# A change to a kernel

A Trainium2 kernel in Tile. Each change is traced through the code before it is run; then its result is given, and at the end why.

## The inputs

From the reference program:

~~~python
D_MODEL = 1024
BATCH = 1
SEQ = 1024
DEPTH = 1
DEC_BATCH = 1
DEC_SEQ = 32
PAST_LEN = 512
CHUNK = 64
Q_BLOCK = 128
PLE_DIM = 256
EPS = 1e-6
A_HEADS = D_MODEL // 128
A_DIM = 64
A_VDIM = 2 * A_DIM
R_HEADS = D_MODEL // 128
R_DK = 64
R_DV = 128
ROPE_BASE = 10000.0
D_FF = -(-8 * D_MODEL // (3 * 256)) * 256
IN_WIDTHS = (
    A_HEADS * 2 * A_DIM,
    A_HEADS * 2 * A_DIM,
    A_HEADS * A_VDIM,
    R_HEADS * R_DK,
    R_HEADS * R_DK,
    R_HEADS * R_DV,
    R_HEADS * R_DV,
    D_MODEL,
    D_MODEL,
)
IN_WIDTH = sum(IN_WIDTHS)
kernel_name = "diffattn_retention_gated_stream_step"
_drawn_inputs = setup_inputs
def setup_inputs(seed: int = 0) -> dict:
    key = jax.random.key(seed)
    ks = jax.random.split(key, 24)
    f32 = jnp.float32
    def nrm(k, shape, s):
        return jax.random.normal(k, shape, f32) * s
    def gain(k, shape):
        return 1.0 + 0.02 * jax.random.normal(k, shape, f32)
    return {
        "x_prompt": nrm(ks[0], (BATCH, SEQ, D_MODEL), 1.0),
        "x_sample": nrm(ks[1], (DEC_BATCH, DEC_SEQ, D_MODEL), 1.0),
        "cache_attn_k": nrm(ks[2], (DEPTH, DEC_BATCH, PAST_LEN, A_HEADS, 2 * A_DIM), 1.0),
        "cache_attn_v": nrm(ks[3], (DEPTH, DEC_BATCH, PAST_LEN, A_HEADS, A_VDIM), 1.0),
        "state_ret": nrm(ks[4], (DEPTH, DEC_BATCH, R_HEADS, R_DK, R_DV), 0.5),
        "p_prompt": nrm(ks[5], (DEPTH, BATCH, SEQ, PLE_DIM), 1.0),
        "p_sample": nrm(ks[6], (DEPTH, DEC_BATCH, DEC_SEQ, PLE_DIM), 1.0),
        "w_in": nrm(ks[7], (DEPTH, D_MODEL, IN_WIDTH), D_MODEL ** -0.5),
        "g_mix_norm": gain(ks[8], (DEPTH, D_MODEL)),
        "g_q_norm": gain(ks[9], (DEPTH, A_DIM)),
        "g_k_norm": gain(ks[10], (DEPTH, A_DIM)),
        "lam_q": nrm(ks[11], (DEPTH, 2, A_DIM), 0.1),
        "lam_k": nrm(ks[12], (DEPTH, 2, A_DIM), 0.1),
        "g_sub_norm": gain(ks[13], (DEPTH, A_VDIM)),
        "g_ret_norm": gain(ks[14], (DEPTH, R_HEADS, R_DV)),
        "w_o": nrm(ks[15], (DEPTH, D_MODEL, D_MODEL), D_MODEL ** -0.5),
        "g_ffn_norm": gain(ks[16], (DEPTH, D_MODEL)),
        "w_ff_gate": nrm(ks[17], (DEPTH, D_MODEL, D_FF), D_MODEL ** -0.5),
        "w_ff_up": nrm(ks[18], (DEPTH, D_MODEL, D_FF), D_MODEL ** -0.5),
        "w_ff_down": nrm(ks[19], (DEPTH, D_FF, D_MODEL), D_FF ** -0.5),
        "g_ple_norm": gain(ks[20], (DEPTH, D_MODEL)),
        "w_ple": nrm(ks[21], (DEPTH, PLE_DIM, D_MODEL), PLE_DIM ** -0.5),
        "w_ple_gate": nrm(ks[22], (DEPTH, D_MODEL, D_MODEL), D_MODEL ** -0.5),
    }
def setup_inputs(seed=0):
    import zlib
    import numpy as np
    out = dict(_drawn_inputs(seed))
    spreads = {}
    factors = {'g_q_norm': 6.523,
     'lam_k': 8.0,
     'g_sub_norm': 6.88,
     'g_ret_norm': 8.0,
     'g_ffn_norm': 4.478,
     'g_ple_norm': 8.0}
    for name, (base, spread) in spreads.items():
        noise = np.random.default_rng([zlib.crc32(name.encode()), seed]).standard_normal(out[name].shape)
        drawn = base * np.exp(spread * noise) if base else spread * noise
        out[name] = __import__('jax').numpy.asarray(drawn.astype(out[name].dtype))
    for name, factor in factors.items():
        out[name] = (out[name] * factor).astype(out[name].dtype)
    return out
~~~

## The kernel

This version passes the check below. Parts that the changes do not touch are left out, as marked.

~~~python
import math
from contextlib import ExitStack
import numpy as np
import concourse.bass as bass
import concourse.bass_isa as bass_isa
import concourse.tile as tile
from concourse import mybir
from concourse._compat import with_exitstack
F32 = mybir.dt.float32
F16 = mybir.dt.float16
BF16 = mybir.dt.bfloat16
I32 = mybir.dt.int32
# ... lines 13 to 17 left out
P = 128
D = 1024
KD = D // P
T = 1056
TP = 1024
TS = 32
NT = 9
H = 8
# ... lines 26 to 28 left out
CH = 352
NCH = 3
NW = 4
WIDTH = (352, 352, 176, 176)
# ... lines 33 to 36 left out
NEG = -3.0e38
# ... lines 38 to 52 stand in the diff
def DM(mb):
    return {"D": mb * 2.9}
def X(us):
    return {"D": us}
def xbar(tiles):
    return 1.15 + 0.006 * tiles
def landed(tiles):
    return ("delay", 1.3 + 0.02 * tiles)
def either(*ds):
    out = {}
    for d in ds:
# ... lines 64 to 71 stand in the diff
        self.ready, self.n, self.now = [], 0, 0.0
    def add(self, gen, prio=0, at=None):
        self.n += 1
        self._step([gen, prio, self.n, self.now if at is None else at, None, False], None)
    def _step(self, c, value):
        while True:
# ... lines 78 to 83 left out
            if isinstance(spec, dict):
                if c[5] and "M" not in spec:
                    c[3] += LAT
                elif "M" in spec and not c[5]:
                    c[3] += MARGIN
# ... lines 89 to 91 left out
            kind, key = spec
            if kind == "get":
                pool = self.buffers[key]
                if not pool:
                    self.waiting[key].append(c)
# ... lines 97 to 100 left out
            elif kind == "put":
                if self.waiting[key]:
                    w = self.waiting[key].pop(0)
# ... lines 104 to 107 left out
                else:
                    self.buffers[key].append(c[3])
            elif kind == "later":
                self.add(iter_later(*key), c[1], c[3])
            elif kind == "set":
                self.events[key] = c[3]
                t = c[3]
                for w in self.sleepers.pop(key, []):
# ... lines 116 to 118 left out
            elif kind == "prio":
                c[1] = key
            elif kind == "delay":
                c[3] += key
            elif kind == "wait":
                if key not in self.events:
                    self.sleepers.setdefault(key, []).append(c)
                    return
                c[3] = max(c[3], self.events[key])
    def run(self):
        while self.ready:
            best = None
# ... lines 131 to 142 stand in the diff
def iter_later(key, us):
    yield ("delay", us)
    yield ("put", key)
def drain(gen):
    spec = next(gen, None)
    while spec is not None:
        try:
            spec = gen.send(next(iter(spec)) if isinstance(spec, dict) else None)
# ... lines 151 to 153 left out
def kernel_body(
# ... lines 155 to 166 left out
    ckT: bass.AP,
    cv: bass.AP,
# ... lines 169 to 179 left out
):
    nc = tc.nc
    DT = tc.tile_pool
# ... lines 183 to 187 left out
    mix_d = dram.tile([H, P, 2, T], F16, name="mix_d")
# ... lines 189 to 191 left out
    def p2of(out, src, n, tag, norm=False):
        c = sm(n, tag + "c")
        yield V(n)
        nc.vector.tensor_scalar(out=c, in0=src, scalar1=1e-6 if tag == "gn" else 1e-36 if norm else 1e-18,
# ... lines 196 to 213 left out
    mixun = const.tile([P, H], F32, name="mixun")
# ... lines 215 to 221 left out
    def spread_max(amax, n, tag, at_bank=None):
        if at_bank is None:
            yield ("wait", "id")
        key, pool = at_bank or ("o", ps_o)
        yield ("get", key)
# ... lines 227 to 233 stand in the diff
            row = mc[0:1]
# ... lines 235 to 241 left out
    def weight_scale(amax, n, gi, tag, pool=True, norm=False, total=False, at_bank=None):
        p2 = sm(n, tag + "p2", 3)
        if total:
            if at_bank is None:
                yield ("wait", "id")
            key, psum = at_bank or ("o", ps_o)
            yield ("get", key)
            yield M(0.06)
            ps = psum.tile([P, 512], F32, tag=key, name="mt")[:, 0:1]
            nc.tensor.matmul(out=ps, lhsT=ones16, rhs=amax, start=True, stop=True)
            yield ("delay", 0.3 if at_bank else 0.0)
            yield from p2of(p2, ps, n, tag, norm)
            yield ("put", key)
        elif pool:
            yield G(0, 0.1)
# ... lines 257 to 287 left out
    def norm_steps(acc, dg, tag, split, late=0, W=CH):
# ... lines 289 to 315 left out
    def square_sum(pool, xf, k0, k1, acc, W=CH):
        for k in range(k0, k1):
            sq = acc if k == 0 else pool.tile([P, W], F32, tag="sq", name="sq")
            nc.scalar.activation(sq, xf(k), AF.Square)
# ... lines 320 to 325 stand in the diff
    def load_block_steps(src, w, b, gi, tag, rowf, out, tail=False, due=None, late=None, hold=None):
        yield ("get", "st")
        st = stage()[:, 0:KD * 256].rearrange("p (k c) -> p k c", k=KD)
        if due == 0:
            if b:
                yield ("wait", "wl0")
            for q in range(4):
                yield DM(0.25)
                nc.sync.dma_start(out=st[:, 2 * q:2 * q + 2], in_=src[:, 2 * q:2 * q + 2])
            yield ("set", "wl%d" % b)
        else:
            yield DM(1.0)
            nc.sync.dma_start(out=st, in_=src)
            yield ("delay", 3.0)
        norm = rowf is None and not tail
        am4 = sm(4, "wam4", 3)
        am8 = sm(8, "wam8%d" % b, 1) if rowf is not None else None
        for q in range(4):
# ... lines 344 to 346 left out
            if norm:
                if q % 2:
                    yield S(1024, 0.24)
# ... lines 350 to 356 stand in the diff
                nc.vector.tensor_reduce(out=am8[:, 2 * q:2 * q + 2], in_=sq, axis=AX.X, op=ALU.max, apply_absolute_value=True)
# ... lines 358 to 364 left out
        else:
            nc.vector.tensor_reduce(out=am, in_=am4 if rowf is None else am8, axis=AX.X, op=ALU.max)
        s, d = yield from weight_scale(am, 1, gi, tag + str(b), tail, norm, norm)
# ... lines 368 to 412 left out
    with ExitStack() as pa:
# ... lines 414 to 499 left out
        def const_b():
            yield ("wait", ("n", 0))
            yield ("get", "th")
            yield ("get", "z")
            rows_sb = wk.tile([P, 3, P], F32, tag="th", name="th").rearrange("p a c -> p (a c)")
# ... lines 505 to 509 left out
            yield ("delay", 2.0)
# ... lines 511 to 516 left out
            nc.vector.tensor_reduce(out=gam, in_=rows_sb[:, 0:256].rearrange("p (a c) -> p a c", a=2),
                                    axis=AX.X, op=ALU.max, apply_absolute_value=True)
# ... lines 519 to 533 left out
            yield V(2)
# ... lines 535 to 546 stand in the diff
            nc.scalar.activation(le, ls, AF.Exp)
# ... lines 548 to 568 left out
            yield ("put", "th")
            yield ("put", "z")
            yield ("set", "const")
        def norm_x(i):
# ... lines 573 to 582 left out
            yield ("get", "xc")
# ... lines 584 to 586 left out
            yield ("delay", 3.0)
# ... lines 588 to 601 left out
            if i == 0:
                yield ("set", ("n", 0))
            if i == 0:
                yield ("wait", "id")
            for b in range(2):
# ... lines 607 to 611 left out
                if b:
                    yield ("put", "xc")
                    xdone.append(i)
                    if len(xdone) == NT:
# ... lines 616 to 624 stand in the diff
        def project(w, ps, i, s):
            t0 = i * P
            if i < NT - 1:
                for k in range(KD):
# ... lines 629 to 632 left out
                    xhi = xh[:, k, 0, t0:t0 + P]
                    nc.tensor.matmul(out=ps, lhsT=xhi, rhs=w[:, k, 0], start=(k == 0), stop=False)
                    nc.tensor.matmul(out=ps, lhsT=xhi, rhs=w[:, k, 1], start=False, stop=False)
                    nc.tensor.matmul(out=ps, lhsT=xh[:, k, 1, t0:t0 + P], rhs=w[:, k, 0], start=False, stop=(k == KD - 1))
# ... lines 637 to 646 left out
        def fold(i, ps):
            if i < NT - 1:
                return ps, "pj"
            yield ("get", "su")
            yield S(P)
# ... lines 652 to 658 stand in the diff
                nc.tensor.transpose(out=ps[:, g * P:g * P + P], in_=suz[:, g], identity=id32)
# ... lines 660 to 666 stand in the diff
            return r
        def prep_head_a(h, w, e):
# ... lines 669 to 671 left out
            if h > 1:
# ... lines 673 to 680 stand in the diff
            nc.vector.tensor_scalar(out=do_p, in0=dA[1], scalar1=lun, scalar2=_f(2.0 ** 20), op0=ALU.mult, op1=ALU.mult)
# ... lines 682 to 684 left out
            yield ("set", ("pa", h))
        def cache_steps(h, dA, e):
# ... lines 687 to 697 stand in the diff
            sq = pp_.tile([P, 1024], F32, tag="p", name="csq").bitcast(BF16)
            for m, (n, src) in enumerate(((1024, st[:, 0:1024]), (512, st[:, 1024:1536]))):
                yield ("prio", 2 if due - at[0] > FAR else -2)
                yield S(n, 0.24)
                nc.scalar.activation(sq[:, 0:n], src, AF.Square, accum_out=am[:, m:m + 1])
            yield ("put", "p")
            yield ("get", "o")
            yield M(0.06)
# ... lines 706 to 712 stand in the diff
            nc.vector.scalar_tensor_tensor(out=ar[:, 1:2], in0=dv, scalar=dv, in1=pt[:, 1:2], op0=ALU.mult, op1=ALU.max)
# ... lines 714 to 737 left out
            for m in range(2):
                yield ("prio", 2 if due - at[0] > FAR else -2)
                yield S(512, 0.08)
                nc.scalar.activation(kcs[:, m], kc[:, m], AF.Copy, scale=s[:, 0:1])
                yield V(512, 1.0, 0.06)
                nc.vector.scalar_tensor_tensor(out=kcs[:, 2 + m], in0=kc[:, m], scalar=s[:, 0:1], in1=kcs[:, m],
                                               op0=ALU.mult, op1=ALU.subtract)
            yield S(512, 0.08)
            nc.scalar.activation(vcs[:, :, 0], vc, AF.Copy, scale=s[:, 1:2])
            yield V(512, 1.0, 0.06)
            nc.vector.scalar_tensor_tensor(out=vcs[:, :, 1], in0=vc, scalar=s[:, 1:2], in1=vcs[:, :, 0],
# ... lines 749 to 751 left out
            yield ("set", ("cache", h))
        def attend(key, i, R, q4, sblocks, masked, vblocks, NK, sc_ap, do_ap):
# ... lines 754 to 756 left out
            for ms in ((0, 1),) if NK <= 512 else ((0,), (1,)):
                yield ("get", "sc")
                yield M(len(ms) * (2 * NK / 2400.0 + 0.03))
                ps = ps_s.tile([P, 1024], F32, tag="sc", name="sc")
                for m in ms:
                    for b0, n, kts in sblocks:
                        o = ps[0:R, 512 * ms.index(m) + b0:512 * ms.index(m) + b0 + n]
                        nc.tensor.matmul(out=o, lhsT=q4[:, m, 0:R], rhs=kts[:, m], start=True, stop=False)
                        if masked and b0 + n == NK:
                            nc.tensor.matmul(out=o[:, n - 64:n], lhsT=mrow[:, 0:R], rhs=mneg, start=False, stop=False)
                        nc.tensor.matmul(out=o, lhsT=q4[:, m, 0:R], rhs=kts[:, 2 + m], start=False, stop=True)
# ... lines 768 to 774 stand in the diff
                g = yield either(V(1, 1.0, 0.06), G(1, 0.2))
                ENG[g].tensor_scalar(out=nb[0:R, mc], in0=nm[0:R, mc], scalar1=sc_ap[0:R], scalar2=None, op0=ALU.mult)
                for m in ms:
                    yield ("get", "p")
                    yield S(NK, 0.14)
                    pt = pp_.tile([P, 1024], F32, tag="p", name="p")
                    if NK % P and not m:
                        nc.gpsimd.memset(pt[:, NK:NK + P - NK % P], 0.0)
                    p0 = 512 * ms.index(m)
                    nc.scalar.activation(pt[0:R, 0:NK], ps[0:R, p0:p0 + NK], AF.Exp, bias=nb[0:R, m:m + 1], scale=sc_ap[0:R],
# ... lines 785 to 794 left out
            p0, p1 = pm[0][0:R, 0:NK], pm[1][0:R, 0:NK]
            yield V(NK, 1.0, 0.06)
# ... lines 797 to 801 left out
            NB = nb_ * P
            pf = pm[1].bitcast(F16)
            hi, lo, src = pf[0:R, 0:NB], pf[0:R, NB:2 * NB], pm[0][0:R, 0:NB]
            g = yield either(S(NB, 0.05), V(NB, 1.0, 0.06))
            if g == "S":
                nc.scalar.activation(hi, src, AF.Copy, scale=lsc[0:R])
            else:
                nc.vector.tensor_scalar(out=hi, in0=src, scalar1=lsc[0:R], scalar2=None, op0=ALU.mult)
# ... lines 810 to 847 left out
        def rotary(h, i, R, zr):
# ... lines 849 to 851 left out
            yield G(128)
# ... lines 853 to 855 left out
            yield G(128)
# ... lines 857 to 859 left out
            yield G(64)
            nc.gpsimd.tensor_tensor(out=qkv[0:R, :, 0], in0=ta[0:R, :, 0], in1=tb[0:R, :, 1], op=ALU.subtract)
            yield G(64)
            nc.gpsimd.tensor_tensor(out=qkv[0:R, :, 1], in0=ta[0:R, :, 1], in1=tb[0:R, :, 0], op=ALU.add)
        def values(h, i, R, ps, kv, zr, dA, e, buf, key):
            yield ("prio", -1)
            t0 = i * P
            yield S(P, 0.05)
            nc.scalar.activation(kv[0:R, 1], ps[0:R, 256:384], AF.Copy, scale=dA[1][0:R])
# ... lines 869 to 873 left out
            for b in range(2):
# ... lines 875 to 881 stand in the diff
            yield ("prio", 1)
            yield ("set", ("v",) + key)
            yield from rotary(h, i, R, zr)
            yield ("put", "rot")
            yield ("set", ("rot", h, i))
        def unit_a(h, i, ps, dA, e):
            R, RT = P, P if i < NT - 1 else TS
            t0 = i * P
# ... lines 890 to 898 left out
            yield ("get", "kv")
            kv = wk.tile([P, 2, P], F32, tag="kv", name="kv", bufs=3)
            if h * NT + i >= NQ:
                yield ("wait", ("ret",) + divmod(h * NT + i - NQ, NT))
            yield ("get", "rot")
            zr = wk.tile([P, P], F32, tag="zr", name="zr")
            flow.add(values(h, i, R, ps, kv, zr, dA, e, buf, (h, i)), 1)
            yield ("prio", 0)
            zg = z.rearrange("p a (b c) -> p (a b) c", b=2)
            yield ("get", "sqz")
# ... lines 909 to 915 stand in the diff
            r = yield from rms_small(ss, R, 4, "qk")
            g = yield either(G(256), V(256))
            ENG[g].tensor_tensor(out=zg[0:R], in0=zg[0:R], in1=r[0:R].unsqueeze(2).broadcast_to([R, 4, 64]), op=ALU.mult)
            g = yield either(G(256), V(256))
            ENG[g].tensor_tensor(out=z[0:R], in0=z[0:R], in1=gqk[0:R], op=ALU.mult)
# ... lines 921 to 928 stand in the diff
            yield ("get", "qst")
# ... lines 930 to 945 left out
            yield X(xbar(2 * R // 16))
            nc.sync.dma_start_transpose(out=q4[:, :, 0:R], in_=rows[:, 0:256])
            yield X(xbar(4 * RT // 16))
            nc.sync.dma_start_transpose(out=kT[:, :, t0:t0 + RT], in_=rows[0:RT, 256:768])
            yield landed(4 * RT // 16)
            yield ("put", "qst")
            if i < NT - 1:
                if i:
                    yield ("wait", ("k", h, i - 1))
                yield ("set", ("k", h, i))
                NK = t0 + P
                sblocks = [(b0, min(512, NK - b0), kT[:, :, b0:min(b0 + 512, NK)]) for b0 in range(0, NK, 512)]
                yield from attend((h, i), i, R, q4, sblocks, True, [(P, vh[:, j, 0], vh[:, j, 1]) for j in range(i + 1)],
                                  NK, scs, e["do_p"])
            else:
                sblocks = [(0, PAST, e["kcs"]), (PAST, TS, kT[:, :, t0:t0 + TS])]
# ... lines 962 to 965 left out
            yield ("set", ("oa", h, i))
        def prep_head_b(h, w, e):
# ... lines 968 to 970 left out
            if h > 1:
# ... lines 972 to 978 stand in the diff
            bd = sm(1, "bd")
# ... lines 980 to 997 left out
            yield ("set", ("pb", h))
            if h + 1 == H:
                yield ("set", "mixun")
        def retention(h, i, R, vr, e, box):
            yield ("wait", ("rot", h, i))
            yield ("get", "o")
            yield M(0.11)
# ... lines 1005 to 1013 stand in the diff
                yield ("wait", ("S",) + divmod(h * NT + i - 1, NT))
# ... lines 1015 to 1019 left out
# ... lines 1020 to 1026 stand in the diff
            nc.tensor.matmul(out=por, lhsT=inn[0:R, 0:R], rhs=vr[0:R], start=(S_in is None), stop=True)
# ... lines 1028 to 1034 stand in the diff
                nc.vector.tensor_scalar(out=Sq, in0=pr[0:64, 384:512], scalar1=gT, scalar2=None, op0=ALU.mult)
            else:
                nc.vector.tensor_tensor(out=Sq, in0=S_in[0:64], in1=pr[0:64, 384:512], op=ALU.add)
                yield V(128, 0.5)
                nc.vector.tensor_scalar(out=Sq, in0=Sq, scalar1=gT, scalar2=None, op0=ALU.mult)
            yield ("put", "o")
# ... lines 1041 to 1047 stand in the diff
            yield ("wait", ("pb", h))
# ... lines 1049 to 1051 left out
            yield ("get", "ret")
# ... lines 1053 to 1055 left out
            yield ("get", "th")
            yield S(P, 0.05)
            th = wk.tile([P, 3, P], F32, tag="th", name="th")
            nc.scalar.activation(th[0:R, 0], ps[0:R, 128:256], AF.Tanh, scale=hdB[0:R, 0:1])
# ... lines 1060 to 1066 stand in the diff
            yield ("put", buf)
# ... lines 1068 to 1070 left out
            yield ("put", "ret")
            por = box[0]
            yield S(P, 0.0)
            sq = wk.tile([P, P], F32, tag="sqj", name="sqj", bufs=1)
# ... lines 1075 to 1081 stand in the diff
            g = yield either(G(P), V(P))
            ENG[g].tensor_tensor(out=of[0:R], in0=gu[0:R], in1=of[0:R], op=ALU.mult)
            yield V(P)
            nc.vector.scalar_tensor_tensor(out=of[0:R], in0=th[0:R, 2], scalar=1.0, in1=of[0:R], op0=ALU.add, op1=ALU.mult)
# ... lines 1086 to 1088 left out
            nc.vector.scalar_tensor_tensor(out=mx[0:R], in0=th[0:R, 1], scalar=1.0, in1=oa[0:R, (h * NT + i) % NQ], op0=ALU.add, op1=ALU.mult)
            yield ("set", ("mx", h, i))
            yield ("put", "th")
            g = yield either(G(P), V(P))
            ENG[g].tensor_tensor(out=mx[0:R], in0=mx[0:R], in1=of[0:R], op=ALU.add)
            yield ("get", "ms")
            yield S(P, 0.05)
            ms = wk.tile([P, 2, P], F16, tag="ms", name="ms")
            nc.scalar.activation(ms[:, 0], mx, AF.Copy, scale=smx)
            yield V(P, 1.0, 0.06)
            nc.vector.scalar_tensor_tensor(out=ms[:, 1], in0=mx, scalar=smx, in1=ms[:, 0], op0=ALU.mult, op1=ALU.subtract)
            yield ("get", "mix")
            mt = hp.tile([P, 2, P], F16, tag="mixT", name="mixT", bufs=4)
            yield X(xbar(2 * RT // 16))
# ... lines 1103 to 1111 stand in the diff
            def steps(b0, b1):
                if b0 == 0:
                    yield ("get", "w")
                    res.extend(pair_tile())
                    yield ("set", ("wt", ab, h))
                yield ("wait", ("wt", ab, h))
                for b in range(b0, b1):
                    yield from load_block_steps(win[h, 2 * ab + b], res[0], b, 0, "wAB"[1 + ab], None, res[1],
                                                due=h * NT + ab * (LAG if h else 9))
                    yield ("set", ("w", ab, h, b))
# ... lines 1122 to 1126 left out
        tail = dict(wos=[None, None])
        def load_wo_0():
# ... lines 1129 to 1131 left out
            tail["wos"][0] = w, d
            for j in range(2):
                yield from load_block_steps(wo[j], w, j, None, "o", mixun, d)
            yield ("set", "wo0")
        def load_wo_1(j):
            yield ("wait", "wo0")
            yield ("wait", "ple")
            def late():
                if j == 0:
                    yield ("get", "w")
                    tail["wos"][1] = pair_tile()
                    yield ("set", "wo1")
                yield ("wait", "wo1")
                tail["wos"][1][1][j] = d[j]
                return tail["wos"][1][0]
            d = [None, None]
            if j:
                tail["hold"] = {}
            yield from load_block_steps(wo[2 + j], None, j, None, "o", mixun, d, late=late, hold=tail["hold"] if j else None)
        def load_ple():
# ... lines 1152 to 1154 left out
            for n, (src, c, o) in enumerate(((pT, T, 0), (wple, D, 4 * T))):
# ... lines 1156 to 1159 left out
                nc.sync.dma_start(out=st, in_=src)
                yield ("delay", 2.0)
# ... lines 1162 to 1170 stand in the diff
                for k, cs in cuts:
# ... lines 1172 to 1182 left out
            tail["ple"] = parts + [d]
            yield ("set", "ple")
        def ple(part):
            yield ("wait", "ple")
            pp16, wp16, pd = tail["ple"]
            for m in (2 * part,):
                for pair in (((m, 0), (m, 1)), ((m + 1, 0), (m + 1, 1)), ((m, 2), (m + 1, 2))):
                    for n, (j, c) in enumerate(pair):
                        yield ("get", "pj")
                        yield M(0.89)
                        pp = ps_j.tile([P, 512], F32, tag="pj", name="pj")[:, 0:CH]
                        js, cs = slice(j * P, (j + 1) * P), slice(c * CH, (c + 1) * CH)
                        for k in range(2):
# ... lines 1196 to 1202 stand in the diff
                            nc.scalar.activation(pws[:, n], pp, AF.Copy, scale=pd)
# ... lines 1204 to 1207 left out
                    if c < 2:
                        nc.sync.dma_start(out=pw_d[j, :, 0:2 * CH], in_=pws.rearrange("p a t -> p (a t)"))
                    else:
# ... lines 1211 to 1219 stand in the diff
            flow.add(const_c(), 0)
# ... lines 1221 to 1226 left out
            for s in range(NT * H + LAG):
                at[0] = s
                h, i = divmod(s, NT)
                if h < H:
# ... lines 1231 to 1244 left out
                    if i == 4 and h + 1 < H:
# ... lines 1246 to 1249 left out
                    if i == 4 and h + 1 == H:
# ... lines 1251 to 1260 left out
                    yield ("set", ("pA", s + 1))
# ... lines 1262 to 1264 left out
                if s >= LAG:
# ... lines 1266 to 1271 left out
                    ps = ps_j.tile([P, 512], F32, tag="pj", name="pj")
# ... lines 1273 to 1280 stand in the diff
                        yield ("put", "w")
# ... lines 1282 to 1288 stand in the diff
            flow.add(stream(), 3)
# ... lines 1290 to 1292 left out
    def bank():
        return psb.tile([P, 512], F32, tag="ps", name="ps")[:, 0:CH]
# ... lines 1295 to 1298 left out
    with ExitStack() as pc:
# ... lines 1300 to 1304 left out
        def down_mm(ps, wt, js, c, first=True, last=True):
            cs = slice(c * CH, (c + 1) * CH)
# ... lines 1307 to 1313 left out
        with ExitStack() as pw:
# ... lines 1315 to 1318 left out
            xc = pb.enter_context(DT(name="xcB", bufs=4))
            wos = tail["wos"]
            mixs = xh1 = tail["mixs"]
# ... lines 1322 to 1329 left out
            ROWS = (1, 2)
            def parts16(key, out, src):
                p, name, k = key
                n, CW = ROWS[p], WIDTH[2 * p]
# ... lines 1334 to 1338 left out
            def sums(c, k):
                p, CW = c // 2, WIDTH[c]
# ... lines 1341 to 1359 left out
                else:
                    for j in range(n):
                        yield ("wait", ("o", 0, "t2", k + j))
                    t2 = xfs[0][:, lo, 0:CW]
# ... lines 1364 to 1372 left out
            def residual(c):
                p, odd = divmod(c, 2)
                CW = WIDTH[c]
                cs = span(c)
                xf = xc.tile([P, KD, CW], F32, tag="xf%d" % p, name="xf", bufs=2)
# ... lines 1378 to 1380 left out
                n = ROWS[p]
# ... lines 1382 to 1388 stand in the diff
                    nc.sync.dma_start(out=x1_d[m, :, cs], in_=xf[:, m])
# ... lines 1390 to 1393 left out
                    yield S(n * CW, 0.05)
                    sq = wkb.tile([P, CH], F32, tag="sq", name="sq")[:, 0:n * CW] if m >= n else acc
                    nc.scalar.activation(sq.rearrange("p (a c) -> p a c", a=n), xf[:, m + 1 - n:m + 1], AF.Square)
                    if m >= n:
                        yield V(n * CW)
# ... lines 1399 to 1401 left out
                yield ("delay", 2.0 if c + 1 < NW else 0.5)
                yield M(0.3)
                B = CW // 4
                ps = pss.tile([P, 512], F32, tag="ss", name="ss")
                for b in range(4):
# ... lines 1407 to 1416 stand in the diff
                dg = wkb.tile([P, CH], F32, tag="dg", name="dg")[:, 0:CW]
# ... lines 1418 to 1420 left out
                yield ("delay", 2.0 if c + 1 < NW else 0.5)
                yield M(0.5)
# ... lines 1423 to 1429 stand in the diff
                    if k % n:
# ... lines 1431 to 1437 left out
            def split(j, w, s, i, src):
                yield S(HK * P, 0.18)
                nc.scalar.activation(w[:, i, 0], src, AF.Copy, scale=s)
                yield ("delay", 0.4)
                yield V(HK * P, 1.0, 0.06)
                nc.vector.scalar_tensor_tensor(out=w[:, i, 1], in0=src, scalar=s, in1=w[:, i, 0], op0=ALU.mult, op1=ALU.subtract)
                yield ("set", ("gw", j, i))
            def comb_w(out, in0, in1, op):
                yield G(HK * P, 0.1)
                nc.gpsimd.tensor_tensor(out=out, in0=in0, in1=in1, op=op)
                yield ("delay", 0.6)
            def load_gu(j):
# ... lines 1450 to 1453 left out
                yield ("delay", 2.0)
                yield ("get", "w")
                yield ("delay", 0.6)
# ... lines 1457 to 1493 left out
            def load_dn(m):
# ... lines 1495 to 1529 left out
                yield ("set", ("dn", m))
            def gu_out(key, j, cs, pg, pu):
                hd, CW = gus[j][1], WIDTH[2 * key[1]]
                yield ("get", "th")
                yield S(CW, 0.15)
                th = tp.tile([P, CH], F32, tag="th", name="th", bufs=2)[:, 0:CW]
                nc.scalar.activation(th, pg, AF.Tanh, scale=hd)
                yield V(CW)
                nc.vector.scalar_tensor_tensor(out=th, in0=th, scalar=1.0, in1=pg, op0=ALU.add, op1=ALU.mult)
                yield V(CW)
                nc.vector.scalar_tensor_tensor(out=th, in0=th, scalar=_f(2.0 ** -28), in1=pu, op0=ALU.mult, op1=ALU.mult)
                hi = a_row(j)[:, 0, cs]
                yield S(CW, 0.05)
                nc.scalar.activation(hi, th, AF.Copy, scale=_f(2.0 ** -11))
                yield V(CW)
                nc.vector.scalar_tensor_tensor(out=a_row(j)[:, 1, cs], in0=hi, scalar=-2048.0, in1=th,
                                               op0=ALU.mult, op1=ALU.add)
                yield ("put", "th")
                yield ("set", ("go",) + key)
            def gu_sums(j, p):
                ca, cb = span(2 * p), span(2 * p + 1)
                CW = WIDTH[2 * p]
                def sn(tag):
                    return tp.tile([P, CH], F32, tag=tag, name=tag, bufs=2)[:, 0:CW]
                def product(n):
                    yield ("wait", ("pp", j, p, n))
# ... lines 1556 to 1562 stand in the diff
                    ps = yield from product(n)
                    yield S(CW, 0.03)
# ... lines 1565 to 1572 left out
                yield V(CW)
# ... lines 1574 to 1617 left out
            def stream_bc():
# ... lines 1619 to 1621 left out
                for c in range(NW):
# ... lines 1623 to 1629 left out
                    for m in range(KD):
# ... lines 1631 to 1634 left out
                        ms = slice(m % 4 * P, (m % 4 + 1) * P)
# ... lines 1636 to 1742 left out
    with ExitStack() as pe:
# ... lines 1744 to 1746 left out
        for c in range(NCH):
# ... lines 1748 to 1752 left out
            for m in range(KD):
                if c + 1 < NCH and m == 3:
                    norm2(wk, accs[c + 1], xts[c + 1], c + 1)
                ms = slice(m % 4 * P, (m % 4 + 1) * P)
                wt = wps[m // 4][0]
                n = 2 if (c, m) == (NCH - 1, KD - 1) else 1
                for j in range(n):
# ... lines 1760 to 1766 left out
                    th = wk.tile([P, CH], F32, tag="th", name="th")[:, js]
# ... lines 1768 to 1792 left out
def _layout(i):
# ... lines 1794 to 1822 left out
    cv = a["cache_attn_v"][0, 0].reshape(4, P, H, P)
# ... lines 1824 to 1834 left out
def _assemble(yT, kvo, ro):
    y = yT.reshape(D, T).T
    kv = kvo.transpose(2, 1, 0, 3)
# ... lines 1838 to 1857 left out
~~~

## The check

Each version is built for the chip and then run in the instruction-level simulator with its race detector on. The run must end, and the outputs must be finite and agree with the reference within bounds. A version can fail by a data race, a semaphore race, a deadlock, NaN or inf, wrong values, a read of memory that it has not written, or a refusal by the build. The simulator fills memory that was never written with NaN and refuses most reads of bytes that still belong to an earlier tile. Tile gives a tile its slot at its first write; tiles of one tag take their slots in the order in which the code first writes them, while other ready work may be reordered; a deadlock over slots is found when the kernel is built. The race detector takes semaphore waits and drains, with what follows from them, as order. Queue order serves between TensorE's matmuls and transposes, except in the row-tile case below; on another engine it does not order a compute instruction's write after an earlier compute instruction's read, whatever the distance. It also counts as data races, when nothing orders them, two engines on one PSUM bank and 32-partition quadrant, reads included; two matmuls from different row tiles of one tiling mode into one bank and quadrant; and two Pool instructions in which different Q7 cores both read or both write the same 16 partitions, the cores being counted from each operand's start partition. A wait on an engine's compute instruction covers its earlier compute instructions. Most reads of SBUF or PSUM bytes last written under another tensor's name are refused, padding included.

## Change 1, to the kernel above

~~~diff
--- before.py
+++ after.py
@@ -38,15 +38,21 @@
 LAG = 4
 NQ = 6
 FAR = 4
-MARGIN = 0.3
+MARGIN = 0.8
 def _f(x):
     return float(x)
 LAT = 0.13
+class Own(float):
+    pass
 def V(n, f=1.0, x=0.0):
+    return {"V": Own(0.07 + x + f * n / 960.0)}
+def VP(n, f=1.0, x=0.0):
     return {"V": 0.07 + x + f * n / 960.0}
 def S(n, x=0.0):
     return {"S": 0.1 + x + n / 1200.0}
 def G(n, x=0.0):
+    return {"G": Own(0.15 + x + 0.0021 * n)}
+def GP(n, x=0.0):
     return {"G": 0.15 + x + 0.0021 * n}
 def M(us):
     return {"M": us}
@@ -64,8 +70,10 @@
         out.update(d)
     return out
 class Flow:
-    def __init__(self, buffers):
+    def __init__(self, buffers, shared=False):
+        self.shared = shared
         self.free = {e: 0.0 for e in "MVSGD"}
+        self.port = {"V": 0.0, "G": 0.0}
         self.buffers = {k: [0.0] * n for k, n in buffers.items()}
         self.waiting = {k: [] for k in buffers}
         self.events, self.sleepers = {}, {}
@@ -131,12 +139,16 @@
             for c in self.ready:
                 for e, us in c[4].items():
                     start = max(c[3], self.free[e])
+                    if self.shared and isinstance(us, Own):
+                        start = max(start, self.port["G" if e == "V" else "V"])
                     k = (start + 0.0 if len(c[4]) == 1 else start + 0.3 * us, c[1], c[2])
                     if best is None or k < best[0]:
                         best = (k, c, e, start, us)
             _, c, e, start, us = best
             self.ready.remove(c)
             self.free[e] = start + us
+            if isinstance(us, Own):
+                self.port[e] = start + us
             c[3] = start + us + (0.0 if e == "M" else LAT)
             self._step(c, e)
         assert not self.sleepers and not any(self.waiting.values())
@@ -227,7 +239,7 @@
         yield M(0.1)
         pt = pool.tile([P, 512], F32, tag=key, name="mt")
         nc.tensor.transpose(out=pt[0:n, 0:P], in_=amax, identity=id32)
-        yield V(P)
+        yield VP(P)
         mc = sm(1, tag + "mc")
         nc.vector.tensor_reduce(out=mc[0:n], in_=pt[0:n, 0:P], axis=AX.X, op=ALU.max)
         if n == 1:
@@ -320,6 +332,15 @@
             if k:
                 nc.vector.tensor_tensor(out=acc, in0=acc, in1=sq, op=ALU.add)
     ENG = {"V": nc.vector, "S": nc.scalar, "G": nc.gpsimd}
+    def store(out, in_, key, us, event=None):
+        yield ("delay", us)
+        yield X(0.5)
+        nc.sync.dma_start(out=out, in_=in_)
+        if event:
+            yield ("set", event)
+        if key:
+            yield ("delay", 2.5)
+            yield ("put", key)
     def copy(e, out, in_):
         (nc.scalar.copy if e == "S" else ENG[e].tensor_copy)(out, in_)
     at = [0]
@@ -350,7 +371,7 @@
                     nc.scalar.activation(w[:, 2 * q - 2:2 * q + 2, 1, 256 * b:256 * b + 256].bitcast(BF16),
                                          st[:, 2 * q - 2:2 * q + 2], AF.Square, accum_out=am4[:, q // 2:q // 2 + 1])
                 continue
-            yield V(512)
+            yield VP(512)
             if rowf is None:
                 nc.vector.tensor_reduce(out=am4[:, q:q + 1], in_=sq, axis=AX.XY, op=ALU.max, apply_absolute_value=True)
             else:
@@ -535,12 +556,12 @@
             nc.vector.tensor_scalar(out=kbound, in0=gam[:, 1:2], scalar1=64.0, scalar2=gam[:, 1:2], op0=ALU.mult, op1=ALU.mult)
             yield V(128)
             nc.vector.tensor_scalar(out=gsub, in0=rows_sb[:, 256:384], scalar1=_f(1.0 - LAM_INIT), scalar2=None, op0=ALU.mult)
-            yield V(128)
+            yield VP(128)
             nc.vector.tensor_reduce(out=mb_a, in_=gsub, axis=AX.X, op=ALU.max, apply_absolute_value=True)
             yield V(128)
             nc.vector.tensor_tensor(out=lam_sb[:, 0], in0=lam_sb[:, 0], in1=lam_sb[:, 1], op=ALU.mult)
             ls = sm(2, "ls")
-            yield V(128)
+            yield VP(128)
             nc.vector.tensor_reduce(out=ls, in_=lam_sb[:, 0].rearrange("p (b c) -> p b c", b=2), axis=AX.X, op=ALU.add)
             le = sm(2, "le")
             yield S(2)
@@ -616,9 +637,9 @@
                         yield ("put", "w")
                 ks = slice(4 * b, 4 * b + 4)
                 hi, lo = [xh[:, ks, a, i * P:i * P + P] if i < NT - 1 else xs[:, ks, a * TS:(a + 1) * TS] for a in range(2)]
-                g = yield either(S(4 * R), V(4 * R))
+                g = yield either(S(4 * R), VP(4 * R))
                 copy(g, hi, pt)
-                yield V(4 * R)
+                yield VP(4 * R)
                 nc.vector.tensor_tensor(out=lo, in0=pt, in1=hi, op=ALU.subtract)
                 yield ("put", "o")
             yield ("set", ("x", i))
@@ -652,7 +673,7 @@
             su = wk.tile([P, 4, TS], F32, tag="su", name="su", bufs=1)
             psv = ps[:, 0:8 * TS].rearrange("p (g a c) -> p g a c", g=4, a=2)
             nc.scalar.copy(su, psv[:, :, 1])
-            yield V(P)
+            yield VP(P)
             nc.vector.tensor_tensor(out=suz[:, :, 0:TS], in0=psv[:, :, 0], in1=su, op=ALU.add)
             yield M(0.5)
             for g in range(4):
@@ -660,7 +681,7 @@
             yield ("put", "su")
             return ps, "pj"
         def rms_small(ss, R, n, tag):
-            yield G(0, 0.5 + 0.2 * n)
+            yield GP(0, 0.5 + 0.2 * n)
             r = sm(n, tag + "r", 6)
             nc.gpsimd.tensor_scalar(out=ss[0:R], in0=ss[0:R], scalar1=EPS, scalar2=None, op0=ALU.add)
             nc.gpsimd.tensor_tensor(out=r[0:R], in0=ss[0:R], in1=neghalf[0:R, 0:n], op=ALU.pow)
@@ -673,8 +694,10 @@
                 yield ("wait", ("b", h - 2, NT - 1))
             dA = w[1]
             s0 = s02[:, h % 2]
+            yield X(0.5)
             nc.sync.dma_start(out=s0[0:64], in_=st0[h])
             gr = hp.tile([P, P], F32, tag="grn", name="grn", bufs=2)
+            yield X(0.5)
             nc.sync.dma_start(out=gr, in_=grn[h])
             yield V(1, 1.0, 0.08)
             do_p = sm(1, "dop")
@@ -687,11 +710,11 @@
             yield ("get", "st")
             st = stage()
             kc = st[:, 0:1024].rearrange("p (m c) -> p m c", m=2)
-            nc.sync.dma_start(out=kc[0:64], in_=ckT[h])
-            nc.sync.dma_start(out=kc[64:128], in_=ckT[h])
             vc = st[:, 1024:1536].rearrange("p (a c) -> p a c", a=4)
-            nc.sync.dma_start(out=vc, in_=cv[h])
-            yield ("delay", 6.0)
+            for dst, src in ((kc[0:64], ckT[h]), (kc[64:128], ckT[h]), (vc, cv[h])):
+                yield X(0.9)
+                nc.sync.dma_start(out=dst, in_=src)
+            yield ("delay", 4.0)
             am = sm(2, "cam")
             due = h * NT + NT - 1
             yield ("get", "p")
@@ -706,7 +729,7 @@
             pt = ps_o.tile([P, 512], F32, tag="o", name="mt")[:, 0:2]
             nc.tensor.matmul(out=pt, lhsT=ones16, rhs=am.bitcast(BF16).rearrange("p (c t) -> p c t", t=2)[:, :, 1], start=True, stop=True)
             ar = sm(2, "car")
-            yield V(1, 1.0, 0.3)
+            yield VP(1, 1.0, 0.3)
             nc.vector.tensor_tensor(out=ar[:, 0:1], in0=pt[:, 0:1], in1=kbound, op=ALU.max)
             dv = sm(1, "cdv")
             nc.vector.tensor_scalar(out=dv, in0=dA[1], scalar1=_f(2.0 ** 35), scalar2=None, op0=ALU.mult)
@@ -768,7 +791,7 @@
                 if m:
                     yield ("put", "q4")
                     yield ("set", ("s",) + key)
-                yield V(NK * len(ms))
+                yield VP(NK * len(ms))
                 mc = slice(ms[0], m + 1)
                 pv = ps[0:R, 0:512 * len(ms)].rearrange("p (m c) -> p m c", m=len(ms))[:, :, 0:NK] if NK <= 512 else ps[0:R, 0:NK]
                 nc.vector.tensor_reduce(out=nm[0:R, mc], in_=pv, axis=AX.X, op=ALU.max, negate=True)
@@ -875,7 +898,7 @@
                 yield S(64, 0.05)
                 nc.scalar.activation(zr[0:R, 64 - 64 * b:128 - 64 * b], ps[0:R, 384 + 64 * b:448 + 64 * b], AF.Copy,
                                      scale=e["ddec"][0:R, b:b + 1])
-            yield V(P)
+            yield VP(P)
             nc.vector.scalar_tensor_tensor(out=vh[0:R, i, 1], in0=ps[0:R, 256:384], scalar=vs_, in1=vh[0:R, i, 0],
                                            op0=ALU.mult, op1=ALU.subtract)
             yield ("put", buf)
@@ -909,7 +932,7 @@
             yield S(256)
             sq = wk.tile([P, 4, 64], F32, tag="sqz", name="sqz")
             nc.scalar.activation(sq[0:R], zg[0:R], AF.Square, scale=0.125)
-            yield V(256)
+            yield VP(256)
             ss = sm(4, "qss", 6)
             nc.vector.tensor_reduce(out=ss[0:R], in_=sq[0:R], axis=AX.X, op=ALU.add)
             yield ("put", "sqz")
@@ -921,8 +944,7 @@
             yield ("wait", ("v", h, i))
             yield G(128)
             nc.gpsimd.tensor_tensor(out=kv[0:R, 0], in0=z[0:R, 1], in1=kun[0:R].broadcast_to([R, P]), op=ALU.mult)
-            nc.sync.dma_start(out=kvo[h, t0:t0 + RT], in_=kv[0:RT])
-            yield ("later", ("kv", 3.0))
+            flow.add(store(kvo[h, t0:t0 + RT], kv[0:RT], "kv", 2.0))
             if i == NT - 1:
                 yield V(P, 0.5)
                 nc.vector.tensor_scalar(out=z[0:R, 1], in0=z[0:R, 1], scalar1=e["kre"][0:R], scalar2=None, op0=ALU.mult)
@@ -972,7 +994,7 @@
                 yield ("wait", ("b", h - 2, NT - 1))
             mbr = sm(1, "mbr")
             dB = w[1]
-            yield V(128)
+            yield VP(128)
             nc.vector.tensor_reduce(out=mbr, in_=e["gr"], axis=AX.X, op=ALU.max, apply_absolute_value=True)
             yield V(1)
             nc.vector.tensor_scalar(out=mbr, in0=mbr, scalar1=dB[0], scalar2=_f(2.0 ** 31), op0=ALU.mult, op1=ALU.mult)
@@ -1005,9 +1027,9 @@
             pr = ps_o.tile([P, 512], F32, tag="o", name="pr")
             nc.tensor.transpose(out=pr[:, 0:P], in_=qk[:, (h * NT + i) % NQ], identity=id32)
             q0 = qz[(h * NT + i) % 2]
-            g = yield either(V(128), S(128, -0.06))
+            g = yield either(VP(128), S(128, -0.06))
             copy(g, q0[0:64], pr[64:128, 0:P])
-            g = yield either(V(128), S(128, -0.06))
+            g = yield either(VP(128), S(128, -0.06))
             qT = wk.tile([P, P], F32, tag="qT", name="qT")
             copy(g, qT, pr[:, 0:P])
             if h or i:
@@ -1020,7 +1042,7 @@
             if S_in is not None:
                 nc.tensor.matmul(out=por, lhsT=q0, rhs=S_in, start=True, stop=False)
             nc.tensor.matmul(out=pr[:, 384:512], lhsT=qk[:, (h * NT + i) % NQ], rhs=vr, start=True, stop=True)
-            yield V(128)
+            yield VP(128)
             inn = wk.tile([P, P], F32, tag="inn", name="inn")
             nc.vector.tensor_tensor(out=inn[0:R, 0:R], in0=pr[0:R, 256:256 + R], in1=cmask[0:R, 0:R], op=ALU.mult)
             yield M(0.22)
@@ -1028,7 +1050,7 @@
             box.append(por)
             yield ("set", ("ret", h, i))
             gT = _f((1.0 - 2.0 ** (-5 - h)) ** (P if i < NT - 1 else TS))
-            yield V(128)
+            yield VP(128)
             Sn = S2[:, (h * NT + i) % 2]
             Sq = Sn[0:64]
             if S_in is None:
@@ -1041,7 +1063,7 @@
             e["S"] = Sn
             yield ("set", ("S", h, i))
             if i >= NT - 2:
-                nc.sync.dma_start(out=ro[i - (NT - 2), h], in_=Sq)
+                flow.add(store(ro[i - (NT - 2), h], Sq, None, 1.0))
         def unit_b(h, i, ps, dB, e):
             R, RT = P, P if i < NT - 1 else TS
             t0 = i * P
@@ -1060,7 +1082,7 @@
             yield S(256, 0.05)
             nc.scalar.activation(th[0:R, 1:3], ps[0:R, 256:512].rearrange("p (a c) -> p a c", a=2), AF.Tanh,
                                  scale=hdB[0:R, 1:2])
-            yield V(P)
+            yield VP(P)
             gu = wk.tile([P, P], F32, tag="gu", name="gu")
             nc.vector.scalar_tensor_tensor(out=gu[0:R], in0=th[0:R, 0], scalar=1.0, in1=ps[0:R, 128:256],
                                            op0=ALU.add, op1=ALU.mult)
@@ -1075,7 +1097,7 @@
             ss = sm(1, "rss", 6)
             nc.scalar.activation(sq[0:R], por, AF.Square, scale=_f(P ** -0.5), accum_out=ss[0:R])
             r = yield from rms_small(ss, R, 1, "or")
-            yield V(P, 1.0, 0.06)
+            yield VP(P, 1.0, 0.06)
             of = wk.tile([P, P], F32, tag="orf", name="orf", bufs=3)
             nc.vector.scalar_tensor_tensor(out=of[0:R], in0=por, scalar=r[0:R], in1=e["gr"][0:R], op0=ALU.mult, op1=ALU.mult)
             yield ("put", "o")
@@ -1103,9 +1125,7 @@
             nc.sync.dma_start_transpose(out=mt[:, :, 0:RT], in_=ms[0:RT].rearrange("p a c -> p (a c)"))
             yield landed(2 * RT // 16)
             yield ("put", "ms")
-            yield X(0.05)
-            nc.sync.dma_start(out=mix_d[h, :, :, t0:t0 + RT], in_=mt[:, :, 0:RT])
-            yield ("later", ("mix", 2.2))
+            flow.add(store(mix_d[h, :, :, t0:t0 + RT], mt[:, :, 0:RT], "mix", 1.0, ("m", h, i)))
             yield ("put", "B")
             yield ("set", ("b", h, i))
         def load_w(h, ab, res, prio, split=False):
@@ -1162,9 +1182,9 @@
                 am4 = sm(4, "wam4", 3)
                 cuts = [(k, slice(c // 2 * j, c // 2 * (j + 1))) for k in range(2) for j in range(2)]
                 for q, (k, cs) in enumerate(cuts):
-                    yield V(c // 2)
+                    yield VP(c // 2)
                     nc.vector.tensor_reduce(out=am4[:, q:q + 1], in_=st[:, k, cs], axis=AX.X, op=ALU.max, apply_absolute_value=True)
-                yield V(4)
+                yield VP(4)
                 am = sm(1, "wam", 3)
                 nc.vector.tensor_reduce(out=am, in_=am4, axis=AX.X, op=ALU.max)
                 s, d = yield from weight_scale(am, 1, None, "ple%d" % n, False)
@@ -1196,7 +1216,7 @@
                             mm3(pp, wp16[:, 0, k, js], wp16[:, 1, k, js], pp16[:, 0, k, cs], pp16[:, 1, k, cs], k == 0, k == 1)
                         if n == 0:
                             yield ("get", "p")
-                        g = yield either(S(CH), V(CH))
+                        g = yield either(S(CH), VP(CH))
                         if n == 0:
                             pws = pp_.tile([P, 1024], F32, tag="p", name="pws")[:, 0:2 * CH].rearrange("p (a t) -> p a t", a=2)
                         if g == "S":
@@ -1211,9 +1231,11 @@
                         nc.sync.dma_start(out=pw_d[m:m + 2, :, 2 * CH:3 * CH].rearrange("m p t -> p m t"), in_=pws)
                     yield ("later", ("p", 2.2))
         def last_mix():
-            for i in range(NT):
-                yield ("wait", ("b", H - 1, i))
-            nc.sync.dma_start(out=tail["mixs"][:, H - 1], in_=mix_d[H - 1])
+            for j in range(H):
+                for i in range(NT):
+                    yield ("wait", ("m", j, i))
+                yield X(0.5)
+                nc.sync.dma_start(out=tail["mixs"][:, j], in_=mix_d[j])
         def stream():
             env, wAs, wBs = {}, {0: []}, {}
             flow.add(const_a(), 0)
@@ -1273,8 +1295,6 @@
                     yield from project(wBs[h][0], ps, i, s)
                     if (h, i) == (H - 1, NT - 1):
                         tail["mixs"] = xh_pool.tile([P, KD, 2, T], F16, tag="xh", name="mixs")
-                        for j in range(H - 1):
-                            nc.sync.dma_start(out=tail["mixs"][:, j], in_=mix_d[j])
                         flow.add(last_mix(), 0)
                     flow.add(unit_b(h, i, ps, wBs[h][1], env[h]), 0)
                     if i == NT - 1:
@@ -1282,7 +1302,7 @@
             for part in range(4):
                 flow.add(ple(part), 6)
         flow = Flow(dict(pj=3, sc=1, o=3, p=5, A=5, B=3, w=3, st=2, mix=4, z=3, kv=3, rot=2, sqz=2, qst=2, q4=2, aT=2, of=2,
-                         ret=2, th=2, xc=3, su=1, ms=2))
+                         ret=2, th=2, xc=3, su=1, ms=2), True)
         flow.buffers["w"].pop()
         with tc.manual_schedule(engines={mybir.EngineType.PE, mybir.EngineType.DVE, mybir.EngineType.Activation,
                                          mybir.EngineType.Pool}):
@@ -1382,7 +1402,7 @@
                 acc = wkb.tile([P, CH], F32, tag="acc", name="acc")[:, 0:n * CW]
                 for m in range(KD):
                     yield ("wait", ("wo", c, m))
-                    yield V(CW, 1.0, 0.08)
+                    yield VP(CW, 1.0, 0.08)
                     nc.vector.scalar_tensor_tensor(out=xf[:, m], in0=banks[c, m], scalar=wos[m // 4][1][m % 4 // 2], in1=xf[:, m],
                                                    op0=ALU.mult, op1=ALU.add)
                     yield ("put", "ps")
@@ -1407,10 +1427,10 @@
                     for j in range(n):
                         nc.tensor.matmul(out=ps[0:B, CW + b:CW + b + 1], lhsT=acc[:, j * CW + b * B:j * CW + (b + 1) * B],
                                          rhs=ones32[:, 0:1], start=(j == 0), stop=(j + 1 == n))
-                yield V(4, 1.0, 0.1)
+                yield VP(4, 1.0, 0.1)
                 v = sm(4, "nbv")
                 nc.vector.tensor_scalar(out=v[0:B], in0=ps[0:B, CW:CW + 4], scalar1=_f(1.0 / D), scalar2=EPS, op0=ALU.mult, op1=ALU.add)
-                yield G(4, 0.2)
+                yield GP(4, 0.2)
                 r = sm(4, "nbr")
                 nc.gpsimd.tensor_tensor(out=r[0:B], in0=v[0:B], in1=neghalf[0:B], op=ALU.pow)
                 yield V(CW)
@@ -1423,7 +1443,7 @@
                 nc.tensor.matmul(out=ps[:, 0:CW], lhsT=ones32[0:B], rhs=dg[0:B], start=True, stop=True)
                 yield ("put", "acc")
                 for k in (0, 4, 1, 5, 2, 6, 3, 7):
-                    yield V(CW, 1.0, 0.08)
+                    yield VP(CW, 1.0, 0.08)
                     nc.vector.scalar_tensor_tensor(out=xf[:, k], in0=xf[:, k], scalar=gS[:, 1, k:k + 1], in1=ps[:, 0:CW],
                                                    op0=ALU.mult, op1=ALU.mult)
                     k += 1 - n
@@ -1556,7 +1576,7 @@
                     yield ("delay", 0.25)
                     return banks[j, p, n]
                 def comb(out, in0, ps, op=ALU.add):
-                    yield V(CW, 1.0, 0.06)
+                    yield VP(CW, 1.0, 0.06)
                     nc.vector.tensor_tensor(out=out, in0=in0, in1=ps, op=op)
                 u, q, ga, gb_ = sn("snu"), sn("snq"), sn("sna"), sn("snb")
                 for n, t in enumerate((u, q)):
~~~

### Trace

1. Hunks in order.
 - `MARGIN` goes 0.3 to 0.8. `Own`, `VP` and `GP` are added, and `V` and `G` now wrap their cost in `Own`.
 - `Flow.__init__` gains `shared` and `port`, and `Flow.run` reads and updates `port`.
 - Many `V(..)` become `VP(..)`, and two `G(..)` become `GP(..)`. No operand changes.
 - `store` is new: delay, `X(0.5)`, one sync DMA, an optional event, an optional put.
 - `prep_head_a`: `X(0.5)` before the DMAs into `s0` and `gr`.
 - `cache_steps`: three DMAs in a loop with `X(0.9)`; the delay drops from 6.0 to 4.0.
 - `unit_a`: the `kvo` DMA goes through `store` with key `"kv"`.
 - `retention`: the `ro` DMA goes through `store` with no key.
 - `unit_b`: the `mix_d` DMA goes through `store` with key `"mix"` and event `("m", h, i)`.
 - `last_mix` loads all eight heads; the seven loads in `stream` go.
 - The first `Flow` gets `True`.

2. Cost model. `Own` subclasses float, so `start + us` and `start + 0.3 * us` give plain floats. `either` merges dicts and keeps each value's class. The key `(time, c[1], c[2])` is unaffected. With `shared`, a V item starts no earlier than `port["G"]`, and a G item no earlier than `port["V"]`. Example: G(128) starting at 10.0 costs 0.419, so `port["G"]` is 10.419. A ready `V(128)` then starts at 10.419, while a `VP(128)` may start at 10.0. Emission order moves, and with it possibly the engine that an `either` item gets; semaphores are still derived from tile accesses. The real VectorE and GpSimd lock for the shared SBUF port, as the Trainium skill's SBUF page describes, is a stall and not a hazard. This closes as a legality matter; what the new order does to resources is step 9.

3. `drain` sends `next(iter(spec))` for a dict, so it still gets "V" or "G". `GP` and `VP` return the same keys. Closed.

4. `store` as a generator. `flow.add(store(...))` evaluates `kv[0:RT]`, `Sq` and `mt[:, :, 0:RT]` at the call, so later rebinding of names cannot redirect them. `add` steps the new generator at once: it takes its delay and yields `X(0.5)`. The caller is inside its own `_step`, as it already is at `flow.add(values(...), 1)`. Nothing in the printed `add` is disturbed by the nesting. A shifted `self.now` would move only modelled times.

5. `kv`. The question is whether a fourth `kv` tile can be written before the delayed DMA is emitted. The buffers are `kv=3` and the tile call has `bufs=3`. `unit_a` does `yield ("get", "kv")` before `wk.tile`. The only put is now in `store`, after `nc.sync.dma_start` and 2.5 more. Units 0, 1 and 2 take the three tokens, and unit 3 waits until unit 0's store has been emitted. At unit 71 the same holds. The old `("later", ("kv", 3.0))` is gone, so there is no double put. Half `kv[:, 1]` is written in `values` before `("set", ("v",) + key)`. Half `kv[:, 0]` is written by the line just above the store, after the wait on `("v", h, i)`. Both writes are emitted before the DMA, and Tile supplies the semaphore. Closed by the placement of the put.

6. `mix`. `("get", "mix")` precedes `mt = hp.tile(... bufs=4)`, with four tokens, and the put follows the DMA. The xbar write into `mt` is emitted before the store is added. `("put", "B")` and `("set", ("b", h, i))` now come before the store's DMA. Could a waiter on "b" rely on `mix_d`? Visible waiters are the two `("b", h - 2, NT - 1)` waits in the preps, which protect per-head tiles, not `mt`. The one consumer of `mix_d`, `last_mix`, now waits on `("m", j, i)`, which is set after the DMA line. Closed.

7. `last_mix`. For j=0 it waits on ("m",0,0) to ("m",0,8), emits the load of head 0, and so on to j=7 with ("m",7,8). Every unit_b makes one such event: 8 × 9 = 72. Already set events pass by the `key not in self.events` test. So each load of `mix_d[j]` is emitted after nine stores, and Tile tracks the read after write on the DRAM tile. The Trainium skill's DMA page says that issue through one queue does not order a later read after an earlier write; the order here comes from Tile's completion wait. The `mixs` tile takes the `xh` tag's slot at its first DMA, now later than before. The last printed `xh` readers are the matmuls of `project` for (7, 7), emitted before `flow.add(last_mix(), 0)`. All eight slices `[:, j]` are still written, and `run` ends only with no sleepers, so the tail reads a full tile. Closed.

8. `ro`, the unguarded one. `Sq` is `S2[0:64, n % 2]` with n = 9h + i, and the store has no key. For i=7, h=0, n=7, slot 1; the next writer of slot 1 is n=9, unit (1, 0). For i=8, n=8, slot 0; the next writer is n=10. If the DMA were emitted after that write, `ro` would receive the wrong state.
 - Emission comes 1.0 after the store is added, plus any wait for "D".
 - Retention n+2 waits for `("S", n+1)`, and n+1 waits for `("S", n)`. Each link then has the inter-chunk matmuls, a `VP(128)`, `M(0.22)` and another `VP(128)`. With `LAT`, one link is over a microsecond, so two links exceed 2 µs even back to back.
 - Usual pacing is wider: one projection has 24 matmuls of 512 columns, about 5 µs by the skill's warm gap, and each step carries an A and a B projection, near 10 µs. So the distance for n+2 is nearer 20 µs.
 - On "D" a weight load is 2.9 and an xbar about 1.2 to 1.9. The store has priority 0 and an earlier number than later units' transposes, so at equal start it goes ahead of them; a few microseconds of delay fit.
 - For h=7 no later writer exists.
 Once the DMA is emitted first, Tile makes the later write wait. The code holds no event for this, so it closes by margin only.

9. Resource cycles from the moved times. `store` needs only "D", which is never held across a wait, so "kv" and "mix" always return. `retention` takes "o" and waits on `("S", …)` while holding it; with three tokens, an unusual bunching of retentions could matter. Retentions wait on `("rot", h, i)`, and the printed steps are paced by projections, so 0.5 more of `MARGIN` does not bunch three of them. The launch lines are left out. Small tiles such as `sm(4, "qss", 6)` and `sm(1, "rss", 6)` have six slots against the five A and three B tokens. The `p` tokens are released as before.

10. `prep_head_a`. The loads of `s0` and `gr` are emitted before `("set", ("pa", h))`, since the `X` yields come earlier in the same generator. `s02[:, h % 2]` was last read by head h−2, covered by the existing wait on `("b", h - 2, NT - 1)`. The lines binding `e["gr"]` are left out, but a `V(1)` yield already stood between the DMA and the set. Closed.

11. `cache_steps`. `kc[0:64]`, `kc[64:128]` and `vc` get the same sources as before, all under the "st" token, before the squares over `st[:, 0:1536]`. The later `src` loop rebinds the name after its use. The shorter delay is a modelled one; the data wait is Tile's. Closed.

12. Weighing. Every moved DMA keeps its bytes guarded by a token or event except `ro`, which rests on a two-unit ring. That is the riskiest access; the waits `("wait", ("S",) + divmod(h * NT + i - 1, NT))` at n+1 and n+2 give it more time than the 1.0 delay plus likely queueing. Remaining faults would be a late `ro` store (wrong values) or a token cycle under the new order; neither follows from the printed lines. The forecast is a pass.

Verdict before the run: it passes the check (chance of passing: 83 in 100).

### Result

The version passed the check. It also gave the right result on a Trainium2 chip.

## Why change 1 passed

A near version produced NaN or inf:

~~~text
NonfiniteError: mix_d_65 has 8192 nan elements, 3.0303030303030303%
~~~

From that version to this one:

~~~diff
--- before.py
+++ after.py
@@ -333,8 +333,10 @@
                 nc.vector.tensor_tensor(out=acc, in0=acc, in1=sq, op=ALU.add)
     ENG = {"V": nc.vector, "S": nc.scalar, "G": nc.gpsimd}
-    def store(out, in_, key, us):
+    def store(out, in_, key, us, event=None):
         yield ("delay", us)
         yield X(0.5)
         nc.sync.dma_start(out=out, in_=in_)
+        if event:
+            yield ("set", event)
         if key:
             yield ("delay", 2.5)
@@ -1124,5 +1126,5 @@
             yield landed(2 * RT // 16)
             yield ("put", "ms")
-            flow.add(store(mix_d[h, :, :, t0:t0 + RT], mt[:, :, 0:RT], "mix", 1.0))
+            flow.add(store(mix_d[h, :, :, t0:t0 + RT], mt[:, :, 0:RT], "mix", 1.0, ("m", h, i)))
             yield ("put", "B")
             yield ("set", ("b", h, i))
@@ -1230,7 +1232,9 @@
                     yield ("later", ("p", 2.2))
         def last_mix():
-            for i in range(NT):
-                yield ("wait", ("b", H - 1, i))
-            nc.sync.dma_start(out=tail["mixs"][:, H - 1], in_=mix_d[H - 1])
+            for j in range(H):
+                for i in range(NT):
+                    yield ("wait", ("m", j, i))
+                yield X(0.5)
+                nc.sync.dma_start(out=tail["mixs"][:, j], in_=mix_d[j])
         def stream():
             env, wAs, wBs = {}, {0: []}, {}
@@ -1292,6 +1296,4 @@
                     if (h, i) == (H - 1, NT - 1):
                         tail["mixs"] = xh_pool.tile([P, KD, 2, T], F16, tag="xh", name="mixs")
-                        for j in range(H - 1):
-                            nc.sync.dma_start(out=tail["mixs"][:, j], in_=mix_d[j])
                         flow.add(last_mix(), 0)
                     flow.add(unit_b(h, i, ps, wBs[h][1], env[h]), 0)
~~~

The weakest place is the reload of `mix_d`. `store` only queues the write: it yields a delay and `X(0.5)` before `nc.sync.dma_start`, while `unit_b` goes straight on to `yield ("set", ("b", h, i))`. The "b" event therefore no longer means that the store has been emitted. Tile can only make a read wait for a write already emitted; that rule is inferred from the code and the message.

The passing version sets `("m", h, i)` in `store` after its DMA line, and `last_mix` waits for all nine before loading a head.

The near version waited on `("b", H - 1, i)` and then emitted its load with no yield between. A head of `mix_d` has 128 × 2 × 1056 = 270336 elements. 8192 is 3.0303% of that and equals 128 × 2 × 32, exactly the `TS` block of i = 8. The message names no pair; likely it is head 7, whose last store was still queued at its `X(0.5)`, its DMA not yet emitted, when "b" woke `last_mix`. Memory never written is NaN in the simulator, hence the error. On a chip the same order would load whatever those DRAM bytes held (not run).

The kernel before change 1 emitted the store itself before `("set", ("b", h, i))`, which protected the old wait.

The trace in hindsight. The forecast was right. Steps 6 and 7 decided it: "b" now precedes the store, `last_mix` waits on "m", and 8 × 9 = 72 events cover it. Step 8's claim that the `ro` store has "an earlier number than later units' transposes" is a guess: numbers are given at `flow.add`, a later `unit_a` may be added before it, and the launch lines are left out. Step 9 also leaned on those unseen launches, and it counted one "o" token per retention: `yield ("put", "o")` stands both in `retention` and, after `por` is read, in `unit_b`, so each unit appears to hold two of the three and a bunch of two would already matter. The pass settles both doubts for the emitted schedule: `ro` got the right state and no token cycle arose. `ro` still has no event, only timing margin.

To carry over. When a DMA moves into a separately scheduled generator, check that every event its readers wait on is set after the DMA line itself, not after the call that queues it.
